# A change to a kernel

A Trainium2 kernel in Tile for eight cores. Each change is traced through the code before it is run; then its result is given, and at the end why.

## The inputs

From the reference program:

~~~python
D_MODEL = 1024
BATCH = 1
SEQ = 1024
DEPTH = 1
CHUNK = 64
HEAD_DIM = 64
POOL_WINDOWS = (2, 4, 8, 16)
POOL_WIDTH = D_MODEL // 4
POOL_GROUP = POOL_WIDTH // len(POOL_WINDOWS)
DSA_WIDTH = 3 * D_MODEL // 8
DSA_HEADS = DSA_WIDTH // HEAD_DIM
FOX_WIDTH = 3 * D_MODEL // 8
FOX_HEADS = FOX_WIDTH // HEAD_DIM
MIX_WIDTH = POOL_WIDTH + DSA_WIDTH + FOX_WIDTH
IDX_HEADS = 8
IDX_DIM = 32
DSA_TOPK_MAX = 256
DSA_QBLOCK = 32
FOX_QBLOCK = 128
RMS_EPS = 1e-6
IN_SIZES = (
    POOL_WIDTH, POOL_WIDTH,
    DSA_WIDTH, DSA_WIDTH, DSA_WIDTH, DSA_WIDTH,
    IDX_HEADS * IDX_DIM, IDX_DIM, IDX_HEADS,
    FOX_WIDTH, FOX_WIDTH, FOX_WIDTH, FOX_WIDTH,
    FOX_HEADS,
)
IN_COLS = 2 * POOL_WIDTH + 4 * DSA_WIDTH + IDX_HEADS * IDX_DIM + IDX_DIM + IDX_HEADS + 4 * FOX_WIDTH + FOX_HEADS
kernel_name = 'hybrid_pool_dsa_fox_chunk_causal'
_drawn_inputs = setup_float32
def setup_float32(seed: int = 0) -> dict:
    key = jax.random.key(0)
    ks = jax.random.split(key, 9)
    x = jax.random.normal(ks[0], (BATCH, SEQ, D_MODEL), jnp.float32)
    w_in = jax.random.normal(ks[1], (DEPTH, D_MODEL, IN_COLS), jnp.float32) * D_MODEL ** -0.5
    norm_g = 1.0 + 0.02 * jax.random.normal(ks[2], (DEPTH, D_MODEL), jnp.float32)
    pool_w = jax.random.normal(ks[3], (DEPTH, len(POOL_WINDOWS), POOL_GROUP, POOL_GROUP), jnp.float32) * POOL_GROUP ** -0.5
    pool_scale = 1.0 + 0.1 * jax.random.normal(ks[4], (DEPTH, POOL_WIDTH), jnp.float32)
    fox_bf = 3.0 + 0.5 * jax.random.normal(ks[5], (DEPTH, FOX_HEADS), jnp.float32)
    w_out = jax.random.normal(ks[6], (DEPTH, MIX_WIDTH, D_MODEL), jnp.float32) * MIX_WIDTH ** -0.5
    final_g = 1.0 + 0.02 * jax.random.normal(ks[7], (D_MODEL,), jnp.float32)
    return {'x': x, 'w_in': w_in, 'norm_g': norm_g, 'pool_w': pool_w, 'pool_scale': pool_scale,
            'fox_bf': fox_bf, 'w_out': w_out, 'final_g': final_g}
def setup_float32(seed=0):
    import zlib
    import numpy as np
    out = dict(_drawn_inputs(seed))
    spreads = {}
    factors = {'norm_g': 5.933, 'fox_bf': 4.402, 'final_g': 2.861}
    for name, (base, spread) in spreads.items():
        noise = np.random.default_rng([zlib.crc32(name.encode()), seed]).standard_normal(out[name].shape)
        drawn = base * np.exp(spread * noise) if base else spread * noise
        out[name] = __import__('jax').numpy.asarray(drawn.astype(out[name].dtype))
    for name, factor in factors.items():
        out[name] = (out[name] * factor).astype(out[name].dtype)
    return out
def setup_inputs():
    return {k: jnp.asarray(v).astype(jnp.bfloat16) for k, v in setup_float32(0).items()}
~~~

## The kernel

This version passes the check below.

~~~python
import contextlib
import numpy as np
from concourse import mybir
import concourse.bass as bass
F32 = mybir.dt.float32
F16 = mybir.dt.float16
BF = mybir.dt.bfloat16
ALU = mybir.AluOpType
ACT = mybir.ActivationFunctionType
GROUPS = [list(range(8))]
NITER = 9
NEG = -30000.0
def input_shard_spec():
    return {}
def _consts():
    p = np.arange(128)
    g, i = p // 16, p % 16
    lim = np.zeros((8, 128, 8), np.float32)
    pool = np.zeros((8, 128, 8, 128), np.float16)
    for c in range(8):
        pos = 128 * g + 16 * c + i
        n = (pos // 64 + 1) * 64
        n2 = 128 * (g + 1)
        lim[c, :, 0] = pos
        lim[c, :, 1] = n
        lim[c, :, 2] = 1024.0 / n2
        nn = np.maximum(n, 257).astype(np.float64)
        hi = np.sqrt(np.maximum(n2 - 256, 0) / 256.0) + 0.02
        lo = -np.sqrt(np.maximum(n2 / (nn - 255) - 1, 0)) - 0.02
        lo = np.where(n > 256, lo, -1.0)
        hi = np.where(n > 256, hi, 1.0)
        lim[c, :, 3] = 1 - 1024.0 / n2
        lim[c, :, 4] = -np.log(hi - lo)
        lim[c, :, 5] = -1024.0 / n2
        lim[c, :, 6] = -lo / (hi - lo)
        lim[c, :, 7] = np.where(n > 256, 3e38, -1e29)
        hpos = 128 * g + 16 * ((c + 7) % 8) + i
        for wi, wd in enumerate((2, 4, 8, 16)):
            cnt = np.minimum(pos + 1, wd).astype(np.float64)
            for s in range(2):
                src = pos if s == 0 else hpos
                d = pos[None, :] - src[:, None]
                m = ((d >= 0) & (d < wd) & (src[:, None] >= 0)) / cnt[None, :]
                if s == 1:
                    m = m * (src[:, None] // 16 == pos[None, :] // 16 - 1)
                else:
                    m = m * (src[:, None] // 16 == pos[None, :] // 16) - np.eye(128)
                pool[c, :, s * 4 + wi, :] = m
    cst = np.zeros((128, 408), np.float32)
    q2 = np.arange(128)
    cst[:, 0:128] = np.eye(128)
    cst[:, 128:256] = (q2[:, None] % 16 == (np.arange(128) // 8)[None, :])
    cst[:, 256:384] = (q2[:, None] <= q2[None, :])
    cst[:, 384:392] = (q2[:, None] // 16 == np.arange(8)[None, :])
    cst[:, 392:408] = (q2[:, None] // 8 == np.arange(16)[None, :])
    return lim, pool, cst
def kernel(tc, ins, outs):
    nc = tc.nc
    x, w_in, norm_g, pool_w = ins["x"], ins["w_in"], ins["norm_g"], ins["pool_w"]
    pool_scale, fox_bf, w_out, final_g = ins["pool_scale"], ins["fox_bf"], ins["w_out"], ins["final_g"]
    out = outs[0]
    lim_t, pool_t, cst_t = _consts()
    lim_d = nc.inline_tensor(lim_t, name="limtab")
    pool_d = nc.inline_tensor(pool_t, name="pooltab")
    one_d = nc.inline_tensor(np.ones((1, 6144), np.float16), name="onetab")
    cst_d = nc.inline_tensor(cst_t.astype(mybir.dt.np(BF)), name="csttab")
    pid = nc.sync.partition_id()
    wv = w_in[0].rearrange("(k p) c -> p k c", p=128)
    ENG = mybir.EngineType
    with contextlib.ExitStack() as es:
        sb = es.enter_context(tc.sbuf_pool(name="sb", bufs=1))
        wk = es.enter_context(tc.sbuf_pool(name="wk", bufs=2))
        ps = es.enter_context(tc.psum_pool(name="ps", bufs=2))
        es.enter_context(tc.manual_schedule())
        def T(shape, dt, name, tag=None):
            if tag:
                return sb.tile(shape, dt, name=name, tag=tag)
            return sb.tile(shape, dt, name=name)
        def big():
            return ps.tile([128, 1024], F32, name="big", tag="big", bufs=3)
        def small(shape=(128, 512), dt=F32):
            return ps.tile(list(shape), dt, name="small", tag="small", bufs=2)
        mm = nc.tensor.matmul
        dma = nc.sync.dma_start
        def later(inst, after):
            tc.add_manual_dep(inst.ins, after.ins.name, mybir.DependencyInfo(mybir.DependencyClass.Sync, mybir.DependencyReason.DATA), reason="later")
        def bcast(dst, src, **kw):
            with tc.collective(replica_groups=GROUPS, shared_outs=[dst], sems=1) as cc:
                o = kw.pop("view", dst)
                cc.remote_dma_broadcast_einops(o, src, remote_sem=cc.sems[0], **kw)
                cc.wait_inc(cc.sems[0], 16, acquire=[dst])
        ROWS = dict(repeat="R (g i) f -> S (R i) g f", sizes=dict(i=16))
        cst = T([128, 408], BF, "cst")
        nc.scalar.dma_start(out=cst[:], in_=cst_d[:, :])
        g8 = T([8, 128], BF, "g8")
        nc.scalar.dma_start(out=g8[:], in_=norm_g[0].rearrange("(k p) -> k p", k=8))
        nc.scalar.preload_act_table_set("natural_log_exp_and_others")
        xo = T([128, 1024], BF, "xo")
        dma(out=xo[:], in_=x[0].rearrange("(g c i) d -> c g i d", g=8, c=8)[bass.ds(pid, 1), :, :, :].rearrange("o g i d -> (o g) i d"))
        widx = T([128, 8, 296], BF, "widx", tag="s_e")
        dma(out=widx[:], in_=wv[:, :, 2048:2344])
        lim = T([128, 8], F32, "lim")
        dma(out=lim[:], in_=lim_d[bass.ds(pid, 1), :, :].rearrange("o p t -> (o p) t"))
        bfB = T([128, 6], BF, "bfB")
        dma(out=bfB[:], in_=fox_bf[0:1, :].broadcast_to([128, 6]))
        wff = T([128, 8, 6], BF, "wff")
        dma(out=wff[:], in_=wv[:, :, 3880:3886])
        wk_ = [T([128, 8, 384], BF, "wk%d" % a, tag="t_wk%d" % a) for a in range(2)]
        wv_ = [T([128, 8, 384], BF, "wv%d" % a, tag="t_wv%d" % a) for a in range(2)]
        wq_ = [T([128, 8, 384], BF, "wq%d" % a, tag="t_wq%d" % a) for a in range(2)]
        wg_ = [T([128, 8, 384], BF, "wg%d" % a) for a in range(2)]
        Qa = [T([67, 6, 128], F16, "QaF"), T([65, 6, 128], F16, "QaD")]
        Kg = [T([67, 128, 6, 8], F16, "KgF", tag="t_kg"), T([65, 128, 6, 8], F16, "KgD")]
        Vg = [T([128, 8, 390], F16, "VgF"), T([128, 8, 390], F16, "VgD")]
        dma(out=wk_[0][:], in_=wv[:, :, 2728:3112])
        dma(out=wq_[0][:], in_=wv[:, :, 2344:2728])
        dma(out=wv_[0][:], in_=wv[:, :, 3112:3496])
        def const(v, name):
            t = T([128, 1], F32, name)
            nc.vector.memset(t[:], v)
            return t
        eps, tiny, forty, one1 = const(1e-6, "eps"), const(1e-20, "tiny"), const(40.0, "forty"), const(1.0, "one1")
        th = const(0.5, "th")
        L = T([128, 1152], F16, "L")
        nc.gpsimd.memset(L[:].bitcast(F32), 0.0)
        key = T([128, 1024], F32, "key", tag="s_c")
        nc.gpsimd.iota(key[:], pattern=[[1, 1024]], base=0, channel_multiplier=0, allow_small_or_imprecise_dtypes=True)
        key8 = T([128, 8], F32, "key8")
        nc.gpsimd.tensor_copy(key8[:], key[:, 0:8])
        idb = cst[:, 0:128]
        idn = T([128, 128], F16, "idn")
        nc.gpsimd.tensor_copy(idn[:], idb)
        id32 = T([128, 128], F32, "id32")
        nc.gpsimd.tensor_copy(id32[:], idb)
        on32 = T([128, 128], F32, "on32")
        nc.gpsimd.memset(on32[:], 1.0)
        sel = T([128, 24], F32, "sel")
        nc.gpsimd.tensor_copy(sel[:], cst[:, 384:408])
        wrm = T([128, 512], F16, "wrm")
        nc.vector.memset(wrm[:], 0.0)
        psc_ = ps.tile([128, 1024], F32, name="score", tag="big", bufs=3)
        def warm(n):
            for _ in range(n):
                mm(psc_[:, 0:512], wrm[:, 0:128], wrm[:], start=True, stop=True)
        warm(8)
        gT = T([128, 8], F32, "gT")
        pg = small([128, 8], BF)
        nc.tensor.transpose(pg[:], g8[:], cst[0:8, 0:8])
        nc.vector.tensor_copy(gT[:], pg[:])
        px = small([128, 8, 128], BF)
        for k in range(8):
            nc.tensor.transpose(px[:, k, :], xo[:, 128 * k:128 * k + 128], idb)
        xg = T([128, 8, 128], F32, "xg", tag="s_f")
        hb = T([128, 8, 128], BF, "hb")
        lb = T([128, 8, 128], BF, "lb")
        HV = [slice(0, 4), slice(4, 8)]
        for s in HV:
            nc.vector.tensor_tensor(out=xg[:, s, :], in0=px[:, s, :], in1=gT[:, s, None].broadcast_to([128, 4, 128]), op=ALU.mult)
        for s in HV:
            nc.scalar.copy(hb[:, s, :], xg[:, s, :])
            nc.vector.tensor_tensor(out=lb[:, s, :], in0=xg[:, s, :], in1=hb[:, s, :], op=ALU.subtract)
        junkA = T([128, 1024], BF, "junkA")
        def rstd(xt, name):
            ss = T([128, 1], F32, "ss" + name)
            nc.scalar.activation(out=junkA[:], in_=xt, func=ACT.Square, accum_out=ss[:])
            nc.scalar.activation(out=ss[:], in_=ss[:], func=ACT.Ln, scale=1.0 / 1024, bias=eps[:])
            r = T([128, 1], F32, "r" + name)
            nc.scalar.activation(out=r[:], in_=ss[:], func=ACT.Exp, scale=-0.5)
            return r
        ro = rstd(xo[:], "o")
        dg = T([128, 128], F32, "dg")
        nc.gpsimd.tensor_scalar(out=dg[:], in0=id32[:], scalar1=ro[:], scalar2=None, op0=ALU.mult)
        addm = T([128, 1024], F32, "addm")
        nc.vector.tensor_scalar(out=addm[:], in0=key[:], scalar1=lim[:, 1:2], scalar2=-1e30, op0=ALU.is_ge, op1=ALU.mult)
        nc.vector.scalar_tensor_tensor(out=addm[:], in0=key[:], scalar=-1e-6, in1=addm[:], op0=ALU.mult, op1=ALU.add)
        def proj_T(w3, pt=None, ts=range(3)):
            pt = pt or small()
            for t in ts:
                for k in range(8):
                    mm(pt[:, 128 * t:128 * t + 128], w3[:, k, 128 * t:128 * t + 128], hT[:, k, :], start=(k == 0), stop=(k == 7))
            return pt
        def kproj(a, pt=None):
            kT = T([64, 16, 6, 8], F16, "kT%d" % a)
            pt = pt or proj_T(wk_[a])
            v = pt[:, 0:384].rearrange("p (t g i) -> p t g i", t=3, i=16)
            d = kT[:].rearrange("p i (t two) g -> p two t g i", two=2)
            nc.scalar.copy(d[:, 0], v[0:64])
            op = nc.scalar.copy(d[:, 1], v[64:128])
            bcast(Kg[a][0:64], kT[:].rearrange("p i h g -> p (i h g)"), view=Kg[a][0:64].rearrange("p (r i) h g -> p r (i h g)", r=8), repeat="R p f -> S p R f")
            return op
        def vproj(a):
            vo = vos[a]
            pv = small()
            for k in range(8):
                mm(pv[:, 0:384], hT[:, k, :], wv_[a][:, k, :], start=(k == 0), stop=(k == 7))
            op = nc.scalar.copy(vo[:, :, 0:64], pv[:, 0:384].rearrange("p (h d) -> p h d", d=64))
            bcast(Vg[a][:], vo[:].rearrange("p h d -> p (h d)"), **ROWS)
            return op
        def qproj(a):
            pt = proj_T(wq_[a])
            v = pt[:, 0:384].rearrange("p (t q) -> p t q", q=128)
            d = Qa[a][0:64].rearrange("p (t two) q -> p two t q", two=2)
            nc.scalar.activation(out=d[:, 0], in_=v[0:64], func=ACT.Copy, scale=0.125)
            return nc.scalar.activation(out=d[:, 1], in_=v[64:128], func=ACT.Copy, scale=0.125)
        pi = small()
        for k in range(8):
            mm(pi[:, 0:296], hb[:, k, :], widx[:, k, :], start=(k == 0), stop=False)
        for k in range(4):
            mm(pi[:, 0:296], lb[:, k, :], widx[:, k, :], start=False, stop=False)
        prb = small()
        mm(prb[:, 0:128], on32[:], dg[:], start=True, stop=True)
        for k in range(4, 8):
            mm(pi[:, 0:296], lb[:, k, :], widx[:, k, :], start=False, stop=(k == 7))
        warm(4)
        rB = T([128, 128], F32, "rB")
        nc.scalar.copy(rB[:], prb[:, 0:128])
        hT = T([128, 8, 128], F16, "hT")
        for s in HV:
            nc.vector.tensor_tensor(out=hT[:, s, :], in0=xg[:, s, :], in1=rB[:, None, :].broadcast_to([128, 4, 128]), op=ALU.mult)
        zi = T([128, 296], F32, "zi")
        nc.scalar.activation(out=zi[:, 256:296], in_=pi[:, 256:296], func=ACT.Copy, scale=ro[:])
        nc.scalar.activation(out=zi[:, 0:256], in_=pi[:, 0:256], func=ACT.Copy, scale=ro[:])
        k3 = T([128, 96], F16, "k3")
        nc.vector.tensor_copy(k3[:, 0:32], zi[:, 256:288])
        nc.vector.tensor_copy(k3[:, 64:96], zi[:, 256:288])
        nc.vector.tensor_tensor(out=k3[:, 32:64], in0=zi[:, 256:288], in1=k3[:, 0:32], op=ALU.subtract)
        pk = small([96, 128], F16)
        nc.tensor.transpose(pk[:], k3[:], idn[:])
        ptk = proj_T(wk_[0], ts=[0, 1])
        k3T = T([96, 128], F16, "k3T")
        k3op = nc.vector.tensor_copy(k3T[:], pk[:])
        ikg = T([96, 8, 128], F16, "ikg")
        bcast(ikg[:], k3T[:], repeat="R p f -> S p R f")
        iqv = zi[:, 0:256].rearrange("p (h d) -> p h d", h=8)
        q3 = T([128, 8, 96], F16, "q3")
        nc.scalar.copy(q3[:, :, 32:64], iqv)
        nc.vector.tensor_copy(q3[:, :, 0:32], iqv)
        nc.vector.tensor_tensor(out=q3[:, :, 64:96], in0=iqv, in1=q3[:, :, 0:32], op=ALU.subtract)
        A = T([128, 16, 8], F32, "A")
        nc.gpsimd.tensor_tensor(
            out=A[:], in0=cst[:, 128:256].rearrange("p (q h) -> p q h", h=8),
            in1=zi[:, None, 288:296].broadcast_to([128, 16, 8]), op=ALU.mult)
        vos = [T([128, 6, 65], F16, "vo%d" % a) for a in range(2)]
        nc.gpsimd.memset(Qa[0][64:67], -1.0)
        for a in range(2):
            nc.gpsimd.memset(Qa[a][64:65].bitcast(F32), 0.0)
            nc.gpsimd.memset(vos[a][:, :, 64:65], 1.0)
        on16 = T([128, 128], F16, "on16")
        nc.gpsimd.memset(on16[:], 1.0)
        PTs = [T([128, 8, 128], F16, "PT%d" % j) for j in range(3)]
        for t in PTs:
            nc.gpsimd.memset(t[:, 4:8, 0:64], 0.0)
        pq2 = big()
        pq = small([96, 8, 128], F16)
        for h in range(8):
            nc.tensor.transpose(pq[:, h, :], q3[:, h, :], idn[:])
        proj_T(wk_[0], ptk, ts=[2])
        pl = pq2
        mm(pl[:, 0:8], A[:].rearrange("p q h -> p (q h)"), sel[:, 0:8], start=True, stop=True)
        iqT = T([96, 128, 8], F16, "iqT", tag="t_iqT")
        nc.scalar.copy(iqT[:, 64:128, :].rearrange("p q h -> p h q"), pq[:, :, 64:128])
        nc.vector.tensor_copy(iqT[:, 0:64, :].rearrange("p q h -> p h q"), pq[:, :, 0:64])
        iwc = T([128, 8], F32, "iwc")
        nc.vector.tensor_copy(iwc[:], pl[:, 0:8])
        nc.vector.tensor_tensor(
            out=L[:].rearrange("p (g c) -> p g c", c=144)[:, :, 0:16],
            in0=sel[:, None, 8:24].broadcast_to([128, 8, 16]), in1=iwc[:, :, None].broadcast_to([128, 8, 16]), op=ALU.mult)
        later(dma(out=wk_[1][:], in_=wv[:, :, 896:1280]), k3op)
        k0op = kproj(0, ptk)
        pff = small()
        for k in range(8):
            mm(pff[:, 0:6], hT[:, k, :], wff[:, k, :], start=(k == 0), stop=(k == 7))
        warm(3)
        u = T([128, 6], F32, "u")
        nc.vector.tensor_tensor(out=u[:], in0=pff[:, 0:6], in1=bfB[:], op=ALU.add)
        ua = T([128, 6], F32, "ua")
        nc.scalar.activation(out=ua[:], in_=u[:], func=ACT.Abs)
        nc.scalar.activation(out=ua[:], in_=ua[:], func=ACT.Exp, scale=-1.0)
        nc.scalar.activation(out=ua[:], in_=ua[:], func=ACT.Ln, bias=one1[:])
        lf = T([128, 6], F32, "lf")
        lfop = nc.vector.scalar_tensor_tensor(out=lf[:], in0=u[:], scalar=0.0, in1=ua[:], op0=ALU.min, op1=ALU.subtract)
        lc = T([128, 2, 8, 6], F32, "lc")
        lfg = lc[:, 0]
        nc.gpsimd.memset(lc[:, 1, 0, :], 0.0)
        bcast(lfg, lf[:], **ROWS)
        def forget_rows():
            for g in range(1, 8):
                nc.gpsimd.tensor_tensor(out=lc[:, 1, g, :], in0=lc[:, 1, g - 1, :], in1=lc[:, 0, g - 1, :], op=ALU.add)
            l16 = T([128, 2, 2, 48], F16, "l16")
            lcv = lc[:].rearrange("p a g h -> p a (g h)")
            nc.gpsimd.tensor_copy(l16[:, 0], lcv)
            nc.gpsimd.tensor_tensor(out=l16[:, 1], in0=lcv, in1=l16[:, 0], op=ALU.subtract)
            pf = small()
            for j in range(4):
                mm(pf[:, 0:48], (cst[:, 256:384], on16[:])[j // 2], l16[:, j % 2, j // 2, :], start=(j == 0), stop=(j == 3))
            Fc = T([128, 48], F32, "Fc")
            F16t = T([128, 2, 48], F16, "F16t")
            nc.scalar.copy(Fc[:].rearrange("p (h g) -> p h g", h=6), pf[:, 0:48].rearrange("p (g h) -> p h g", h=6))
            op = nc.scalar.copy(F16t[:, 0, :], Fc[:])
            nc.gpsimd.tensor_tensor(out=F16t[:, 1, :], in0=Fc[:], in1=F16t[:, 0, :], op=ALU.subtract)
            for a in range(2):
                dma(out=Kg[0][65 + a:66 + a].rearrange("o m h g -> o m (h g)"), in_=F16t[:, a, :])
            return op
        maskC = T([128, 1024], F16, "maskC")
        def dots(g):
            n = 128 * (g + 1)
            pd = big()
            for h0 in range(0, n, 512):
                m = min(512, n - h0)
                rhs = ikg[:].rearrange("p r (g i) -> p g r i", i=16)[:, h0 // 128:(h0 + m) // 128]
                mm(pd[:, h0:h0 + m], iqT[:, 16 * g:16 * g + 16, :].rearrange("p q h -> p (q h)"), rhs, start=True, stop=True)
            R = wk.tile([128, 1024], F16, name="R", tag="R", bufs=3)
            if g % 2 == 1:
                nc.scalar.activation(out=R[:, 0:n], in_=pd[:, 0:n], func=ACT.Relu)
            else:
                nc.vector.tensor_scalar(out=R[:, 0:n], in0=pd[:, 0:n], scalar1=0.0, scalar2=None, op0=ALU.max)
            return R
        def score(g, R):
            n = 128 * (g + 1)
            for h0 in range(0, n, 512):
                m = min(512, n - h0)
                mm(psc_[:, h0:h0 + m], L[:, 128 * g:128 * g + 128], R[:, h0:h0 + m], start=(g == 7), stop=(g == (0 if h0 == 0 else 4)))
        Rs = {7: dots(7), 6: dots(6)}
        mop = nc.vector.tensor_scalar(out=maskC[:], in0=key[:], scalar1=lim[:, 0:1], scalar2=NEG, op0=ALU.is_gt, op1=ALU.mult)
        for w_, c0 in ((wv_[1], 1280), (wg_[1], 3496)):
            later(dma(out=w_[:], in_=wv[:, :, c0:c0 + 384]), mop)
        warm(2)
        for g in range(7, -1, -1):
            score(g, Rs[g])
            if g >= 2:
                Rs[g - 2] = dots(g - 2)
        bst = T([128, 2, 6], F32, "bst")
        for a in range(2):
            nc.vector.bn_stats(out=bst[:, a, :], in_=psc_[:, 512 * a:512 * a + 512])
        mv = T([128, 2], F32, "mv")
        nc.vector.bn_aggr(out=mv[:], in_=bst[:])
        m2 = T([128, 1], F32, "m2")
        va = T([128, 1], F32, "va")
        t1 = T([128, 1], F32, "t1")
        nc.vector.scalar_tensor_tensor(out=m2[:], in0=mv[:, 0:1], scalar=lim[:, 3:4], in1=mv[:, 0:1], op0=ALU.mult, op1=ALU.mult)
        nc.vector.scalar_tensor_tensor(out=va[:], in0=m2[:], scalar=mv[:, 1:2], in1=tiny[:], op0=ALU.add, op1=ALU.max)
        nc.vector.tensor_scalar(out=t1[:], in0=mv[:, 0:1], scalar1=lim[:, 5:6], scalar2=None, op0=ALU.mult)
        nc.scalar.activation(out=va[:], in_=va[:], func=ACT.Ln, scale=lim[:, 2:3])
        rs = T([128, 1], F32, "rs")
        nc.scalar.activation(out=rs[:], in_=va[:], func=ACT.Exp, scale=-0.5, bias=lim[:, 4:5])
        nb = T([128, 1], F32, "nb")
        nc.scalar.activation(out=nb[:], in_=rs[:], func=ACT.Identity, scale=t1[:], bias=lim[:, 6:7])
        sc = T([128, 1024], F32, "sc", tag="s_d")
        nc.vector.tensor_tensor(out=sc[:], in0=psc_[:], in1=addm[:], op=ALU.add)
        u16 = T([128, 1024], F16, "u16")
        nc.scalar.activation(out=u16[:], in_=sc[:], func=ACT.Relu, scale=rs[:], bias=nb[:])
        qproj(0)
        forget_rows()
        v0op = vproj(0)
        later(dma(out=wg_[0][:], in_=wv[:, :, 1664:2048]), v0op)
        for a in range(2):
            dma(out=Kg[a][64:65].rearrange("o m h g -> o (m h g)"), in_=one_d[:, :])
        def late_loads(q1op):
            wp = T([128, 8, 512], BF, "wp")
            later(dma(out=wp[:], in_=wv[:, :, 0:512]), q1op)
            dma(out=wq_[1][:], in_=wv[:, :, 512:896])
            ptab = T([128, 8, 128], F16, "ptab")
            dma(out=ptab[:], in_=pool_d[bass.ds(pid, 1), :, :, :].rearrange("o p s t -> (o p) s t"))
            pw = T([64, 4, 64], BF, "pw")
            dma(out=pw[:], in_=pool_w[0].rearrange("g c d -> c g d"))
            psc = T([64, 256], BF, "psc")
            dma(out=psc[:], in_=pool_scale[0:1, :].broadcast_to([64, 256]))
            wo5 = T([128, 3, 1024], BF, "wo5", tag="t_wk0")
            wo0 = T([128, 2, 1024], BF, "wo0", tag="t_wq0")
            wo2 = T([128, 3, 1024], BF, "wo2", tag="t_wv0")
            wo = [wo0[:, 0], wo0[:, 1], wo2[:, 0], wo2[:, 1], wo2[:, 2], wo5[:, 0], wo5[:, 1], wo5[:, 2]]
            wov = w_out[0].rearrange("(k p) c -> p k c", p=128)
            dma(out=wo5[:], in_=wov[:, 5:8])
            dma(out=wo0[:], in_=wov[:, 0:2])
            dma(out=wo2[:], in_=wov[:, 2:5])
            gF = T([128, 1024], BF, "gF")
            dma(out=gF[:], in_=final_g[:].rearrange("(o d) -> o d", o=1).broadcast_to([128, 1024]))
            return wp, ptab, pw, psc, wo, gF
        mixed = T([128, 1024], F16, "mixed")
        G = T([128, 1024], F16, "G")
        mx = T([128, 12], F32, "mx")
        nm16 = T([128, 12], F16, "nm16")
        junkS = T([128, 1024], BF, "junkS")
        junk16 = T([128, 1024], F16, "junk16")
        def max_S(a, h, mask=None):
            pS = big()
            kk = 67 if a == 0 else 64
            for hf in range(2):
                rhs = Kg[a][0:kk, :, h, 4 * hf:4 * hf + 4].rearrange("p m g -> p g m")
                mm(pS[:, 512 * hf:512 * hf + 512], Qa[a][0:kk, h, :], rhs, start=True, stop=mask is None)
                if mask is not None:
                    mm(pS[:, 512 * hf:512 * hf + 512], idn[:], mask[:, 512 * hf:512 * hf + 512], start=False, stop=True)
            return pS
        def fox_evac(pS):
            S16 = wk.tile([128, 1024], F16, name="S16", tag="S16", bufs=2)
            return S16, nc.scalar.copy(S16[:], pS[:])
        def fox_max(h, S16):
            nc.vector.tensor_scalar(out=junk16[:], in0=S16[:], scalar1=1.0, scalar2=-60000.0, op0=ALU.mult, op1=ALU.max, accum_out=mx[:, h:h + 1])
        def dsa_max(h, pS):
            nc.vector.tensor_tensor_reduce(out=junkS[:], in0=pS[:], in1=maskD[:], op0=ALU.add, op1=ALU.max, scale=1.0, scalar=-1e30, accum_out=mx[:, 6 + h:7 + h])
        def negmax(a, h0, n):
            j0 = 6 * a + h0
            nc.vector.tensor_scalar(out=nm16[:, j0:j0 + n], in0=mx[:, j0:j0 + n], scalar1=-1.0, scalar2=None, op0=ALU.mult)
            pm = small()
            for j in range(n):
                mm(pm[64:65, 128 * j:128 * j + 128], nm16[:, j0 + j:j0 + j + 1], idn[:], start=True, stop=True)
            nc.scalar.copy(Qa[a][64:65, h0:h0 + n, :], pm[64:65, 0:128 * n].rearrange("p (h q) -> p h q", q=128))
        def att_S(a, h, mask):
            pS = big()
            kk = 67 if a == 0 else 65
            for kb in range(8):
                q0 = 0 if kb < 4 else 64
                o = kb * 128 if kb < 4 else 512 + (kb - 4) * 64
                w = 128 - q0
                mm(pS[:, o:o + w], Kg[a][0:kk, :, h, kb], Qa[a][0:kk, h, q0:128], start=True, stop=False)
                m1 = min(128, 16 * (kb + 1)) if a == 0 else 128
                mm(pS[:, o:o + m1 - q0], mask[:, 128 * kb:128 * kb + 128], idn[:, q0:m1], start=False, stop=True)
            return pS
        cnt = [0]
        def att_E(pS):
            pt = PTs[cnt[0] % 3]
            cnt[0] += 1
            nc.scalar.activation(out=pt[:, 0:4, :], in_=pS[:, 0:512].rearrange("p (k q) -> p k q", q=128), func=ACT.Exp)
            nc.scalar.activation(out=pt[:, 4:8, 64:128], in_=pS[:, 512:768].rearrange("p (k q) -> p k q", q=64), func=ACT.Exp)
            return pt
        def att_V(a, h, pt, po):
            for kb in range(8):
                mm(po[:, 65 * h:65 * h + 65], pt[:, kb, :], Vg[a][:, kb, 65 * h:65 * h + 65], start=(kb == 0), stop=(kb == 7))
        def att_fin(po, c0):
            rv = T([128, 6], F32, "rv%d" % c0)
            pv = po[:, 0:390].rearrange("p (h e) -> p h e", e=65)
            nc.vector.reciprocal(rv[:, :, None], pv[:, :, 64:65])
            o = T([128, 6, 64], F16, "o%d" % c0)
            nc.vector.tensor_tensor(out=o[:], in0=pv[:, :, 0:64], in1=rv[:, :, None].broadcast_to([128, 6, 64]), op=ALU.mult)
            return o
        def gate(o, c0, eng):
            eng.tensor_tensor(out=mixed[:, c0:c0 + 384], in0=o[:].rearrange("p h d -> p (h d)"), in1=G[:, c0:c0 + 384], op=ALU.mult)
        def silu_1(pz, c0, n):
            gr = wk.tile([128, 768], F32, name="gr", tag="gr", bufs=1)
            ge = wk.tile([128, 768], F32, name="ge", tag="ge", bufs=1)
            gh = wk.tile([128, 768], F16, name="gh", tag="gh", bufs=1)
            nc.scalar.activation(out=gr[:, 0:n], in_=pz, func=ACT.Relu, bias=forty[:])
            nc.scalar.copy(gh[:, 0:n], pz)
            return gr, ge, gh, c0, n
        def silu_2(t):
            gr, ge, gh, c0, n = t
            nc.scalar.activation(out=ge[:, 0:n], in_=gr[:, 0:n], func=ACT.Exp, scale=-1.0, bias=forty[:])
        def silu_3(t):
            gr, ge, gh, c0, n = t
            gs = wk.tile([128, 768], F16, name="gs", tag="gs", bufs=1)
            nc.scalar.activation(out=ge[:, 0:n], in_=ge[:, 0:n], func=ACT.Ln, bias=one1[:])
            nc.scalar.activation(out=gs[:, 0:n], in_=ge[:, 0:n], func=ACT.Exp, scale=-1.0)
            nc.gpsimd.tensor_tensor(out=G[:, c0:c0 + n], in0=gh[:, 0:n], in1=gs[:, 0:n], op=ALU.mult)
        def gates():
            pgz = big()
            for (o0, n0, wt) in ((0, 384, lambda k: wg_[0][:, k, :]), (384, 128, lambda k: wg_[1][:, k, 0:128]), (512, 256, lambda k: wg_[1][:, k, 128:384])):
                for k in range(8):
                    mm(pgz[:, o0:o0 + n0], hT[:, k, :], wt(k), start=(k == 0), stop=(k == 7))
            return pgz
        def pool_1():
            ppv = small()
            for k in range(8):
                mm(ppv[:], hT[:, k, :], wp[:, k, :], start=(k == 0), stop=(k == 7))
            pvs = T([128, 256], F16, "pvs")
            nc.scalar.copy(pvs[:], ppv[:, 0:256])
            t = silu_1(ppv[:, 256:512], 0, 256)
            pvg = T([128, 8, 256], F16, "pvg")
            bcast(pvg[:], pvs[:], repeat="R p f -> S p R f")
            pvh = T([128, 256], F16, "pvh")
            hbk = (pid + 7) % 8
            dma(out=pvh[:], in_=pvg[:, bass.ds(hbk, 1), :].rearrange("p o f -> p (o f)"))
            pws = T([64, 256], F16, "pws")
            nc.gpsimd.tensor_tensor(out=pws[:], in0=pw[:].rearrange("p g d -> p (g d)"), in1=psc[:], op=ALU.mult)
            silu_2(t)
            silu_3(t)
            return pvs, pvh, pws
        cn = T([128, 1], F32, "cn")
        ta = T([128, 1], F32, "ta")
        w = 0.5
        S16s = {}
        for it in range(NITER):
            w *= 0.5
            nc.vector.tensor_scalar(out=junk16[:], in0=u16[:], scalar1=th[:], scalar2=0.0, op0=ALU.is_ge, op1=ALU.add, accum_out=cn[:])
            nc.vector.tensor_scalar(out=ta[:], in0=cn[:], scalar1=256.0, scalar2=2 * w, op0=ALU.is_ge, op1=ALU.mult)
            step, op = (w, ALU.subtract) if it < NITER - 1 else (2.0 ** -11, ALU.add)
            nc.vector.scalar_tensor_tensor(out=th[:], in0=ta[:], scalar=step, in1=th[:], op0=op, op1=ALU.add)
            if it == 0:
                S16s[0] = fox_evac(max_S(0, 0, maskC))[0]
                S16s[1] = fox_evac(max_S(0, 1, maskC))[0]
            if 1 <= it <= 6:
                fox_max(it - 1, S16s[it - 1])
            if it == 1:
                kproj(1)
            if it == 2:
                vproj(1)
            if it <= 4 and it >= 1:
                S16s[it + 1], sop = fox_evac(max_S(0, it + 1, maskC))
            if it == 2:
                pgz = gates()
                zt = silu_1(pgz[:, 0:768], 256, 768)
            if it == 3:
                silu_2(zt)
                wp, ptab, pw, psc, wo, gF = late_loads(sop)
            if it == 4:
                negmax(0, 0, 3)
                poF = small()
                pts = [att_E(att_S(0, 0, maskC))]
                silu_3(zt)
            if it == 6:
                negmax(0, 3, 3)
            if 5 <= it:
                h = it - 4
                pts.append(att_E(att_S(0, h, maskC)))
                att_V(0, h - 1, pts[h - 1], poF)
        c16 = T([128, 1024], F16, "c16")
        nc.vector.tensor_scalar(out=c16[:], in0=u16[:], scalar1=th[:], scalar2=0.0, op0=ALU.is_ge, op1=ALU.add, accum_out=cn[:])
        pts.append(att_E(att_S(0, 5, maskC)))
        qproj(1)
        att_V(0, 4, pts[4], poF)
        att_V(0, 5, pts[5], poF)
        w2 = T([128, 1024], F32, "w2", tag="s_c")
        nc.vector.scalar_tensor_tensor(out=w2[:], in0=c16[:], scalar=-1e30, in1=sc[:], op0=ALU.mult, op1=ALU.add)
        oh = T([128, 8], F32, "oh")
        rj = T([128, 1], F32, "rj")
        nc.vector.tensor_scalar(out=rj[:], in0=cn[:], scalar1=-1.0, scalar2=255.0, op0=ALU.mult, op1=ALU.add)
        nc.vector.tensor_scalar(out=rj[:], in0=rj[:], scalar1=7.0, scalar2=0.0, op0=ALU.min, op1=ALU.max)
        m8 = T([128, 8], F32, "m8")
        nc.vector.max(out=m8[:], in_=w2[:])
        nc.vector.tensor_scalar(out=oh[:], in0=key8[:], scalar1=rj[:], scalar2=None, op0=ALU.is_equal)
        tau = T([128, 1], F32, "tau")
        oj = T([128, 8], F32, "oj")
        nc.vector.tensor_tensor_reduce(out=oj[:], in0=oh[:], in1=m8[:], op0=ALU.mult, op1=ALU.add, scale=1.0, scalar=0.0, accum_out=tau[:])
        nc.vector.tensor_scalar(out=tau[:], in0=tau[:], scalar1=-1e29, scalar2=lim[:, 7:8], op0=ALU.max, op1=ALU.min)
        maskD = T([128, 1024], F16, "maskD")
        nc.vector.tensor_scalar(out=maskD[:], in0=sc[:], scalar1=tau[:], scalar2=NEG, op0=ALU.is_lt, op1=ALU.mult)
        mT = T([128, 8, 128], F16, "mT", tag="t_iqT")
        def mix_T(k0, k1):
            pt = small([128, 8, 128], F16)
            for k in range(k0, k1):
                nc.tensor.transpose(pt[:, k, :], mixed[:, 128 * k:128 * k + 128], idn[:])
            nc.scalar.copy(mT[:, k0:k1, :], pt[:, k0:k1, :])
        def out_mm(py2, k0, k1):
            for hf in range(2):
                for k in range(k0, k1):
                    mm(py2[:, 512 * hf:512 * hf + 512], mT[:, k, :], wo[k][:, 512 * hf:512 * hf + 512], start=False, stop=(k == 4))
        oF = att_fin(poF, 640)
        gate(oF, 640, nc.gpsimd)
        poD = small()
        pS = {0: max_S(1, 0), 1: max_S(1, 1)}
        pvs, pvh, pws = pool_1()
        pts = {}
        for h in range(6):
            dsa_max(h, pS[h])
            negmax(1, h, 1)
            if h + 2 < 6:
                pS[h + 2] = max_S(1, h + 2)
            if h == 4:
                mix_T(5, 8)
            pts[h] = att_E(att_S(1, h, maskD))
            if h >= 1:
                att_V(1, h - 1, pts[h - 1], poD)
            if h == 2:
                ppT = small()
                for w in range(4):
                    mm(ppT[0:64, 128 * w:128 * w + 128], pvs[:, 64 * w:64 * w + 64], ptab[:, w, :], start=True, stop=False)
                    mm(ppT[0:64, 128 * w:128 * w + 128], pvh[:, 64 * w:64 * w + 64], ptab[:, 4 + w, :], start=False, stop=True)
                pT = T([64, 512], F16, "pT")
                nc.scalar.copy(pT[:], ppT[0:64, :])
            if h == 3:
                py = small()
                for w in range(4):
                    mm(py[:, 64 * w:64 * w + 64], pT[:, 128 * w:128 * w + 128], pws[:, 64 * w:64 * w + 64], start=True, stop=True)
                nc.vector.tensor_tensor(out=mixed[:, 0:256], in0=py[:, 0:256], in1=G[:, 0:256], op=ALU.mult)
        mix_T(0, 2)
        py2 = big()
        for hf in range(2):
            mm(py2[:, 512 * hf:512 * hf + 512], idn[:], xo[:, 512 * hf:512 * hf + 512], start=True, stop=False)
        out_mm(py2, 5, 8)
        att_V(1, 5, pts[5], poD)
        out_mm(py2, 0, 2)
        gate(att_fin(poD, 256), 256, nc.vector)
        mix_T(2, 5)
        out_mm(py2, 2, 5)
        ry = rstd(py2[:], "y")
        y = T([128, 1024], F32, "y", tag="s_e")
        nc.vector.tensor_tensor(out=y[:], in0=py2[:], in1=gF[:], op=ALU.mult)
        yo = T([128, 1024], BF, "yo")
        nc.vector.tensor_scalar(out=yo[:], in0=y[:], scalar1=ry[:], scalar2=None, op0=ALU.mult)
        ya = T([128, 8, 1024], BF, "ya", tag="t_kg")
        bcast(ya[:], yo[:], repeat="R p f -> S p R f")
        for c in range(8):
            eng = nc.sync if c % 2 == 0 else nc.scalar
            eng.dma_start(out=out[0].rearrange("(g c i) d -> c g i d", g=8, c=8)[c], in_=ya[:, c, :])
~~~

## The check

Each version is built for the chip and then run in the instruction-level simulator with its race detector on. The run must end, and the outputs must be finite and agree with the reference within bounds. A version can fail by a data race, a semaphore race, a deadlock, NaN or inf, wrong values, a read of memory that it has not written, or a refusal by the build. The simulator fills memory that was never written with NaN and refuses most reads of bytes that still belong to an earlier tile. Tile gives a tile its slot at its first write; tiles of one tag take their slots in the order in which the code first writes them, while other ready work may be reordered; a deadlock over slots is found when the kernel is built.

## Change 1, to the kernel above

~~~diff
--- before.py
+++ after.py
@@ -114,6 +114,8 @@
         Vg = [T([128, 8, 390], F16, "VgF"), T([128, 8, 390], F16, "VgD")]
         dma(out=wk_[0][:], in_=wv[:, :, 2728:3112])
         dma(out=wq_[0][:], in_=wv[:, :, 2344:2728])
+        for a in range(2):
+            dma(out=Kg[a][64:65].rearrange("o m h g -> o (m h g)"), in_=one_d[:, :])
         dma(out=wv_[0][:], in_=wv[:, :, 3112:3496])
         def const(v, name):
             t = T([128, 1], F32, name)
@@ -200,8 +202,11 @@
             pt = proj_T(wq_[a])
             v = pt[:, 0:384].rearrange("p (t q) -> p t q", q=128)
             d = Qa[a][0:64].rearrange("p (t two) q -> p two t q", two=2)
-            nc.scalar.activation(out=d[:, 0], in_=v[0:64], func=ACT.Copy, scale=0.125)
-            return nc.scalar.activation(out=d[:, 1], in_=v[64:128], func=ACT.Copy, scale=0.125)
+            for j in range(2):
+                if a == 0:
+                    nc.vector.tensor_scalar(out=d[:, j], in0=v[64 * j:64 * j + 64], scalar1=0.125, scalar2=None, op0=ALU.mult)
+                else:
+                    nc.scalar.activation(out=d[:, j], in_=v[64 * j:64 * j + 64], func=ACT.Copy, scale=0.125)
         pi = small()
         for k in range(8):
             mm(pi[:, 0:296], hb[:, k, :], widx[:, k, :], start=(k == 0), stop=False)
@@ -295,9 +300,9 @@
                 mm(pf[:, 0:48], (cst[:, 256:384], on16[:])[j // 2], l16[:, j % 2, j // 2, :], start=(j == 0), stop=(j == 3))
             Fc = T([128, 48], F32, "Fc")
             F16t = T([128, 2, 48], F16, "F16t")
-            nc.scalar.copy(Fc[:].rearrange("p (h g) -> p h g", h=6), pf[:, 0:48].rearrange("p (g h) -> p h g", h=6))
-            op = nc.scalar.copy(F16t[:, 0, :], Fc[:])
-            nc.gpsimd.tensor_tensor(out=F16t[:, 1, :], in0=Fc[:], in1=F16t[:, 0, :], op=ALU.subtract)
+            nc.vector.tensor_copy(Fc[:].rearrange("p (h g) -> p h g", h=6), pf[:, 0:48].rearrange("p (g h) -> p h g", h=6))
+            nc.vector.tensor_copy(F16t[:, 0, :], Fc[:])
+            op = nc.vector.tensor_tensor(out=F16t[:, 1, :], in0=Fc[:], in1=F16t[:, 0, :], op=ALU.subtract)
             for a in range(2):
                 dma(out=Kg[0][65 + a:66 + a].rearrange("o m h g -> o m (h g)"), in_=F16t[:, a, :])
             return op
@@ -322,7 +327,7 @@
                 mm(psc_[:, h0:h0 + m], L[:, 128 * g:128 * g + 128], R[:, h0:h0 + m], start=(g == 7), stop=(g == (0 if h0 == 0 else 4)))
         Rs = {7: dots(7), 6: dots(6)}
         mop = nc.vector.tensor_scalar(out=maskC[:], in0=key[:], scalar1=lim[:, 0:1], scalar2=NEG, op0=ALU.is_gt, op1=ALU.mult)
-        for w_, c0 in ((wv_[1], 1280), (wg_[1], 3496)):
+        for w_, c0 in ((wv_[1], 1280), (wg_[1], 3496), (wg_[0], 1664)):
             later(dma(out=w_[:], in_=wv[:, :, c0:c0 + 384]), mop)
         warm(2)
         for g in range(7, -1, -1):
@@ -350,35 +355,34 @@
         u16 = T([128, 1024], F16, "u16")
         nc.scalar.activation(out=u16[:], in_=sc[:], func=ACT.Relu, scale=rs[:], bias=nb[:])
         qproj(0)
-        forget_rows()
-        v0op = vproj(0)
-        later(dma(out=wg_[0][:], in_=wv[:, :, 1664:2048]), v0op)
-        for a in range(2):
-            dma(out=Kg[a][64:65].rearrange("o m h g -> o (m h g)"), in_=one_d[:, :])
-        def late_loads(q1op):
-            wp = T([128, 8, 512], BF, "wp")
-            later(dma(out=wp[:], in_=wv[:, :, 0:512]), q1op)
-            dma(out=wq_[1][:], in_=wv[:, :, 512:896])
-            ptab = T([128, 8, 128], F16, "ptab")
-            dma(out=ptab[:], in_=pool_d[bass.ds(pid, 1), :, :, :].rearrange("o p s t -> (o p) s t"))
-            pw = T([64, 4, 64], BF, "pw")
+        fop = forget_rows()
+        wp = T([128, 8, 512], BF, "wp")
+        later(dma(out=wp[:], in_=wv[:, :, 0:512]), fop)
+        vproj(0)
+        kproj(1)
+        vproj(1)
+        def load_q1(after):
+            later(dma(out=wq_[1][:], in_=wv[:, :, 512:896]), after)
+        ptab = T([128, 8, 128], F16, "ptab")
+        pw = T([64, 4, 64], BF, "pw")
+        psc = T([64, 256], BF, "psc")
+        gF = T([128, 1024], BF, "gF")
+        def load_out(after):
+            later(dma(out=ptab[:], in_=pool_d[bass.ds(pid, 1), :, :, :].rearrange("o p s t -> (o p) s t")), after)
             dma(out=pw[:], in_=pool_w[0].rearrange("g c d -> c g d"))
-            psc = T([64, 256], BF, "psc")
             dma(out=psc[:], in_=pool_scale[0:1, :].broadcast_to([64, 256]))
             wo5 = T([128, 3, 1024], BF, "wo5", tag="t_wk0")
             wo0 = T([128, 2, 1024], BF, "wo0", tag="t_wq0")
             wo2 = T([128, 3, 1024], BF, "wo2", tag="t_wv0")
-            wo = [wo0[:, 0], wo0[:, 1], wo2[:, 0], wo2[:, 1], wo2[:, 2], wo5[:, 0], wo5[:, 1], wo5[:, 2]]
             wov = w_out[0].rearrange("(k p) c -> p k c", p=128)
             dma(out=wo5[:], in_=wov[:, 5:8])
             dma(out=wo0[:], in_=wov[:, 0:2])
             dma(out=wo2[:], in_=wov[:, 2:5])
-            gF = T([128, 1024], BF, "gF")
             dma(out=gF[:], in_=final_g[:].rearrange("(o d) -> o d", o=1).broadcast_to([128, 1024]))
-            return wp, ptab, pw, psc, wo, gF
+            return [wo0[:, 0], wo0[:, 1], wo2[:, 0], wo2[:, 1], wo2[:, 2], wo5[:, 0], wo5[:, 1], wo5[:, 2]]
         mixed = T([128, 1024], F16, "mixed")
         G = T([128, 1024], F16, "G")
-        mx = T([128, 12], F32, "mx")
+        mx = T([128, 18], F32, "mx")
         nm16 = T([128, 12], F16, "nm16")
         junkS = T([128, 1024], BF, "junkS")
         junk16 = T([128, 1024], F16, "junk16")
@@ -397,10 +401,15 @@
         def fox_max(h, S16):
             nc.vector.tensor_scalar(out=junk16[:], in0=S16[:], scalar1=1.0, scalar2=-60000.0, op0=ALU.mult, op1=ALU.max, accum_out=mx[:, h:h + 1])
         def dsa_max(h, pS):
-            nc.vector.tensor_tensor_reduce(out=junkS[:], in0=pS[:], in1=maskD[:], op0=ALU.add, op1=ALU.max, scale=1.0, scalar=-1e30, accum_out=mx[:, 6 + h:7 + h])
+            for hf in range(2):
+                c = slice(512 * hf, 512 * hf + 512)
+                mm(pS[:, c], Qa[1][0:64, h, :], Kg[1][0:64, :, h, 4 * hf:4 * hf + 4].rearrange("p m g -> p g m"), start=True, stop=True)
+                nc.vector.tensor_tensor_reduce(out=junkS[:, c], in0=pS[:, c], in1=maskD[:, c], op0=ALU.add, op1=ALU.max, scale=1.0, scalar=-1e30, accum_out=mx[:, 6 + 6 * hf + h:7 + 6 * hf + h])
+            nc.vector.tensor_scalar(out=nm16[:, 6 + h:7 + h], in0=mx[:, 6 + h:7 + h], scalar1=mx[:, 12 + h:13 + h], scalar2=-1.0, op0=ALU.max, op1=ALU.mult)
         def negmax(a, h0, n):
             j0 = 6 * a + h0
-            nc.vector.tensor_scalar(out=nm16[:, j0:j0 + n], in0=mx[:, j0:j0 + n], scalar1=-1.0, scalar2=None, op0=ALU.mult)
+            if a == 0:
+                nc.vector.tensor_scalar(out=nm16[:, j0:j0 + n], in0=mx[:, j0:j0 + n], scalar1=-1.0, scalar2=None, op0=ALU.mult)
             pm = small()
             for j in range(n):
                 mm(pm[64:65, 128 * j:128 * j + 128], nm16[:, j0 + j:j0 + j + 1], idn[:], start=True, stop=True)
@@ -462,7 +471,7 @@
             for k in range(8):
                 mm(ppv[:], hT[:, k, :], wp[:, k, :], start=(k == 0), stop=(k == 7))
             pvs = T([128, 256], F16, "pvs")
-            nc.scalar.copy(pvs[:], ppv[:, 0:256])
+            pvop = nc.scalar.copy(pvs[:], ppv[:, 0:256])
             t = silu_1(ppv[:, 256:512], 0, 256)
             pvg = T([128, 8, 256], F16, "pvg")
             bcast(pvg[:], pvs[:], repeat="R p f -> S p R f")
@@ -471,9 +480,7 @@
             dma(out=pvh[:], in_=pvg[:, bass.ds(hbk, 1), :].rearrange("p o f -> p (o f)"))
             pws = T([64, 256], F16, "pws")
             nc.gpsimd.tensor_tensor(out=pws[:], in0=pw[:].rearrange("p g d -> p (g d)"), in1=psc[:], op=ALU.mult)
-            silu_2(t)
-            silu_3(t)
-            return pvs, pvh, pws
+            return pvs, pvh, pws, pvop, t
         cn = T([128, 1], F32, "cn")
         ta = T([128, 1], F32, "ta")
         w = 0.5
@@ -485,38 +492,39 @@
             step, op = (w, ALU.subtract) if it < NITER - 1 else (2.0 ** -11, ALU.add)
             nc.vector.scalar_tensor_tensor(out=th[:], in0=ta[:], scalar=step, in1=th[:], op0=op, op1=ALU.add)
             if it == 0:
-                S16s[0] = fox_evac(max_S(0, 0, maskC))[0]
-                S16s[1] = fox_evac(max_S(0, 1, maskC))[0]
-            if 1 <= it <= 6:
-                fox_max(it - 1, S16s[it - 1])
-            if it == 1:
-                kproj(1)
-            if it == 2:
-                vproj(1)
-            if it <= 4 and it >= 1:
-                S16s[it + 1], sop = fox_evac(max_S(0, it + 1, maskC))
-            if it == 2:
                 pgz = gates()
                 zt = silu_1(pgz[:, 0:768], 256, 768)
+                S16s[0], sop = fox_evac(max_S(0, 0, maskC))
+                load_q1(sop)
+                S16s[1] = fox_evac(max_S(0, 1, maskC))[0]
+            if it >= 3:
+                fox_max(it - 3, S16s[it - 3])
+                if it <= 6:
+                    S16s[it - 1] = fox_evac(max_S(0, it - 1, maskC))[0]
             if it == 3:
                 silu_2(zt)
-                wp, ptab, pw, psc, wo, gF = late_loads(sop)
             if it == 4:
+                silu_3(zt)
+                pvs, pvh, pws, pvop, zt = pool_1()
+                wo = load_out(pvop)
+            if it == 5:
                 negmax(0, 0, 3)
                 poF = small()
                 pts = [att_E(att_S(0, 0, maskC))]
+                silu_2(zt)
                 silu_3(zt)
-            if it == 6:
+            if it == 8:
                 negmax(0, 3, 3)
-            if 5 <= it:
-                h = it - 4
+            if 6 <= it:
+                h = it - 5
                 pts.append(att_E(att_S(0, h, maskC)))
                 att_V(0, h - 1, pts[h - 1], poF)
         c16 = T([128, 1024], F16, "c16")
         nc.vector.tensor_scalar(out=c16[:], in0=u16[:], scalar1=th[:], scalar2=0.0, op0=ALU.is_ge, op1=ALU.add, accum_out=cn[:])
-        pts.append(att_E(att_S(0, 5, maskC)))
         qproj(1)
-        att_V(0, 4, pts[4], poF)
+        for h in (4, 5):
+            pts.append(att_E(att_S(0, h, maskC)))
+            att_V(0, h - 1, pts[h - 1], poF)
         att_V(0, 5, pts[5], poF)
         w2 = T([128, 1024], F32, "w2", tag="s_c")
         nc.vector.scalar_tensor_tensor(out=w2[:], in0=c16[:], scalar=-1e30, in1=sc[:], op0=ALU.mult, op1=ALU.add)
@@ -546,14 +554,13 @@
         oF = att_fin(poF, 640)
         gate(oF, 640, nc.gpsimd)
         poD = small()
-        pS = {0: max_S(1, 0), 1: max_S(1, 1)}
-        pvs, pvh, pws = pool_1()
+        pM = big()
         pts = {}
+        dsa_max(0, pM)
         for h in range(6):
-            dsa_max(h, pS[h])
+            if h < 5:
+                dsa_max(h + 1, pM)
             negmax(1, h, 1)
-            if h + 2 < 6:
-                pS[h + 2] = max_S(1, h + 2)
             if h == 4:
                 mix_T(5, 8)
             pts[h] = att_E(att_S(1, h, maskD))
~~~

### Trace

1. The hunks, in the diff's order.
 - Head loads: the two `one_d` DMAs into `Kg[a][64:65]` move up between the `wq_[0]` and `wv_[0]` loads.
 - `qproj`: for `a == 0` both halves go to VectorE; for `a == 1` they stay on ScalarE. Nothing is returned now.
 - `forget_rows`: `Fc` and both rows of `F16t` move to VectorE.
 - The `wg_[0]` load joins the loads held behind `mop`.
 - After `qproj(0)`: `wp` is loaded behind `fop`; `kproj(1)` and `vproj(1)` are hoisted. `late_loads` splits into `load_q1` and `load_out`; `ptab`, `pw`, `psc`, `gF` are named outside, with their DMAs inside `load_out`. `mx` grows from 12 to 18 columns.
 - `dsa_max`: does its own matmuls into a passed PSUM tile, half by half, with two accumulator columns, and writes `nm16`; `negmax` skips that for `a == 1`.
 - `pool_1`: returns `pvop` and `t`; its `silu_2`/`silu_3` calls leave.
 - Search loop: gates move to trip 0, the fox maxima run three trips late, and `pool_1` and `load_out` sit in trip 4.
 - Tail: heads 4 and 5 follow `qproj(1)`; one `pM = big()` replaces the `pS` dictionary.

2. Row 64 of `Kg`. Does the early write of ones meet the broadcast? `kproj` broadcasts into `Kg[a][0:64]`, partitions 0 to 63; the DMA takes partition 64, and `forget_rows` takes 65 and 66. The three ranges are disjoint. `one_d` has 6144 values and 128*6*8 = 6144. `Kg[0]` shares tag `t_kg` only with `ya`, first written at the end.

3. `qproj(0)` on VectorE. Input is PSUM fp32 `v[64 * j:64 * j + 64]`, output SBUF fp16 `d[:, j]` on partitions 0 to 63. For j = 1 the input starts at partition 64 and the output at 0; there is a single tensor input, so the two-SBUF-input quadrant hazard in the Trainium skill does not arise. No caller uses the lost return value: `qproj(0)` and `qproj(1)` are bare statements.

4. `forget_rows` on VectorE. `Fc` is read from PSUM `pf` with a permuted view, one PSUM input. `F16t[:, 1]` is `Fc` minus `F16t[:, 0]`, both in SBUF at partition 0. `op` is the subtract, so `fop` exists when `later(dma(out=wp[:]...), fop)` uses it. These accesses stay legal.

5. Weights of the hoisted calls. `kproj(1)` reads `wk_[1]`, loaded from column 896 behind `k3op`. `vproj(1)` reads `wv_[1]`, loaded behind `mop`. `gates()` in trip 0 reads `wg_[0]` and `wg_[1]`, both loaded in that `mop` loop. `qproj(1)` after the loop reads `wq_[1]`, which `load_q1(sop)` writes in trip 0. Every one of these loads is coded before its read.

6. Fox heads by trip. Trip 0 makes `S16s[0]` and `S16s[1]`. Trip 3 runs `fox_max(0)` and then makes `S16s[2]`, so the two `S16` slots suffice; trip 6 makes `S16s[5]`; trip 8 runs `fox_max(5)`. Trip 5 has `negmax(0, 0, 3)` after `fox_max(2)`, and trip 8 has `negmax(0, 3, 3)` after `fox_max(5)`. Does `negmax` spoil the zero row 64 of `Qa[0]` before a later `max_S`? Trip 5 writes heads 0 to 2, while trip 6's `max_S(0, 5, maskC)` uses head 5, still zero. Attention: trips 6, 7, 8 append heads 1, 2, 3 and do `att_V` of 0, 1, 2; the tail loop appends 4 and 5 and does 3 and 4; then 5. All six heads are covered once.

7. Silu buffers, one slot each. The gates' `gr` and `gh` are written in trip 0, `silu_2` runs in trip 3, and `silu_3` in trip 4 precedes `pool_1`'s new `silu_1`. The second set's `silu_2` and `silu_3` come in trip 5 on the new `zt`. In each case the old tile's last reader is coded ahead of the new first write.

8. Trip 4: `pvs, pvh, pws, pvop, zt = pool_1()` followed by `wo = load_out(pvop)`. What does `pool_1` read, and who has written it?
 - `wp`: loaded behind `fop`, before the loop.
 - `hT`: written long before.
 - `pw` and `psc`: read by `nc.gpsimd.tensor_tensor(out=pws[:], in0=pw[:]..., in1=psc[:], op=ALU.mult)`.
 The only writers are `dma(out=pw[:], in_=pool_w[0]...)` and `dma(out=psc[:], in_=pool_scale...)`. Both lie inside `load_out`, whose only call is the next statement, and which needs `pvop`, a value returned by `pool_1`. The bare `pw = T([64, 4, 64], BF, "pw")` only names a tile; nothing fills it.

9. Can scheduling save this? Dependencies come from the order of accesses in the code. The multiply is traced first, so it has no producer of `pw` or `psc` to wait for; the later DMAs are writes following a read and would be placed after it. Before the change `late_loads` ran in trip 3 and `pool_1` came after the loop, so the multiply had its loads. Now 64 x 256 elements of each operand are taken before any write. The tiles do not even have a slot at that point, since a slot comes with the first write.

10. Do the other tiles of `load_out` share the fault? `ptab` is read in the `h == 2` block of the last loop, `gF` at the end, `wo` in `out_mm`; all are coded after trip 4. `wo5`, `wo0`, `wo2` reuse the slots of `wk_[0]`, `wq_[0]`, `wv_[0]`, last read by `kproj(0)`, `qproj(0)`, `vproj(0)`. Only `pw` and `psc` are affected.

11. `dsa_max`. Each half fills one 2 KiB bank, then VectorE reads it with `maskD[:, c]`. Columns `6 + 6 * hf + h` are 6 to 11 and 12 to 17, within 18. `scalar1=mx[:, 12 + h:13 + h]` is a `[P, 1]` fp32 scalar, and the result lands in `nm16[:, 6 + h]`, which `negmax(1, h, 1)` transposes. The next head's matmul into `pM` follows the previous read through Tile's dependency. `pM` occupies one `big` slot, leaving two for `att_S`; after head 5 it is free for `py2`. Row 64 of `Qa[1]` is outside `[0:64]`.

12. Weighing. The one fault found is the unwritten read of `pw` and `psc` in trip 4, and it holds on every schedule because it is in code order. Its form is a read of memory never written, whether met as a tile without a slot or as NaN-filled bytes; NaN in the output would only be a consequence. The forecast is therefore a failure by that read.

Verdict before the run: it reads memory that it has not written, or goes out of bounds (chance of passing: 3 in 100).

### Result

The version read memory that it had not written, or went out of bounds.

~~~text
concourse.bass_interp.WorkerFailure: Worker process crashed during simulation: 2 (exit code 1), 3 (exit code 1), 4 (exit code 1), 5 (exit code 1), 6 (exit code 1), 8 (exit code 1)
Worker 2 raised RuntimeError: Attempt to read data for sbuf tensor pw_538 (id: 94) accessed memory that's uninitialized
(The other workers' errors are in this exception's `raised`, and on stderr.)
~~~

## Trying a fix

Steps 8 and 9 found this fault: worker 2's `pw_538` (id: 94) is the `pw` operand of the `pws` multiply in `pool_1`. A repair can load `pw` and `psc` before that call; `load_out(pvop)` as written cannot move ahead of it, since it needs `pvop`.

~~~diff
--- before.py
+++ after.py
@@ -367,9 +367,9 @@
         pw = T([64, 4, 64], BF, "pw")
         psc = T([64, 256], BF, "psc")
+        dma(out=pw[:], in_=pool_w[0].rearrange("g c d -> c g d"))
+        dma(out=psc[:], in_=pool_scale[0:1, :].broadcast_to([64, 256]))
         gF = T([128, 1024], BF, "gF")
         def load_out(after):
             later(dma(out=ptab[:], in_=pool_d[bass.ds(pid, 1), :, :, :].rearrange("o p s t -> (o p) s t")), after)
-            dma(out=pw[:], in_=pool_w[0].rearrange("g c d -> c g d"))
-            dma(out=psc[:], in_=pool_scale[0:1, :].broadcast_to([64, 256]))
             wo5 = T([128, 3, 1024], BF, "wo5", tag="t_wk0")
             wo0 = T([128, 2, 1024], BF, "wo0", tag="t_wq0")
~~~

Both small loads are now traced before the search loop, so the multiply in trip 4 waits for them. They use slots of their own and add no tile, so the space total stays. On the sync queue they follow `wp`, which is held behind `fop`; no cycle arises. `ptab`, `wo` and `gF` still precede their readers. A second fault in the hoisted broadcasts or in the shared `pM` remains possible, but none shows in the code. Chance of passing: 87 in 100.

The patched version passed the check.

The pass confirms that loading `pw` and `psc` before the loop cures the fault and that it hid no other fault in this check; the patched version was not run on a chip. The patch puts the two loads before their reader. It gives up the hold of these two small loads behind `pvop`. Any place traced before the `pool_1()` call, such as just after `load_q1(sop)` in trip 0, would also supply them.

## Why change 1 failed

The rule is in the message and the check: memory must be written before it is read, and a tile's name writes nothing. In the kernel before the change `late_loads` ran in trip 3 and `pool_1` after the loop, which protected the multiply.

A chip's output would be at risk: the code has the multiply use whatever those bytes hold, and `pws` feeds the pool columns of `mixed` (not run).

The trace in hindsight. Steps 8 and 9 decided it. Step 9's reading of code order is borne out; its "placed after it" for the later DMAs is not shown by the message, nor is its remark that the tiles have no slot: the version was built, and the read was refused for uninitialized bytes of a named tensor. Step 10 rightly kept `ptab`, `gF` and the `wo` tiles out of the fault: the patched version leaves their loads in `load_out` and passes. That pass supports the closings in steps 2 to 7 and 11 for the simulator only. One detail of step 10 is false: `kproj(0, ptk)` is handed its finished PSUM tile and does not read `wk_[0]`, whose last reader is `proj_T(wk_[0], ptk, ts=[2])`, coded before it. That read is still coded long before `wo5`, so the step's conclusion stands.

To carry over. When a change splits a load helper and moves its consumer earlier, list each tile the consumer reads and check that a writing DMA, not just the tile's naming, comes before it in code order.
